# A change to a kernel

A Trainium2 kernel in Tile. Each change is traced through the code before it is run; then its result is given, and at the end why.

## The inputs

From the reference program:

~~~python
D_MODEL = 1024
BATCH = 1
SEQ = 256
DEPTH = 1
HEAD_DIM = 64
HEADS_PER_GROUP = 8
ATTN_GROUPS = ((128, 1), (512, 4), (2048, 16))
N_GROUPS = len(ATTN_GROUPS)
N_ATTN_HEADS = N_GROUPS * HEADS_PER_GROUP
ATTN_WIDTH = HEADS_PER_GROUP * HEAD_DIM
QKV_WIDTH = N_GROUPS * 3 * ATTN_WIDTH
BLOCK = 128
POOL_WINDOWS = (2, 4, 8, 16)
POOL_GROUPS = len(POOL_WINDOWS)
POOL_WIDTH = D_MODEL // 2
PGW = POOL_WIDTH // POOL_GROUPS
NUM_BUCKETS = 32
MAX_DISTANCE = 2048
EPS = 1e-6
SPLIT_SIZES = (QKV_WIDTH, ATTN_WIDTH, POOL_WIDTH, POOL_WIDTH, D_MODEL, D_MODEL)
SPLIT_POINTS = (QKV_WIDTH,
                QKV_WIDTH + ATTN_WIDTH,
                QKV_WIDTH + ATTN_WIDTH + POOL_WIDTH,
                QKV_WIDTH + ATTN_WIDTH + 2 * POOL_WIDTH,
                QKV_WIDTH + ATTN_WIDTH + 2 * POOL_WIDTH + D_MODEL)
IN_WIDTH = QKV_WIDTH + ATTN_WIDTH + 2 * POOL_WIDTH + 2 * D_MODEL
DEPTH_2 = 2
GRID_W = 64
CTX_LEN = 256
MIX_HALF = D_MODEL // 2
RET_HEADS = 4
def setup_inputs(seed=0):
    out = dict(first_inputs(seed))
    for name, value in second_inputs(seed + 1).items():
        if name != "x":
            out[name + "_2"] = value
    return out
def setup_inputs(seed=0):
    import zlib
    import numpy as np
    out = dict(_drawn_inputs(seed))
    spreads = {}
    factors = {'norm_g': 3.026,
     'b_ada': 8.0,
     'ev_gla_gk_b_2': 8.0,
     'ev_gla_norm_g_2': 28.425,
     'od_sink_2': 35.451}
    for name, (base, spread) in spreads.items():
        noise = np.random.default_rng([zlib.crc32(name.encode()), seed]).standard_normal(out[name].shape)
        drawn = base * np.exp(spread * noise) if base else spread * noise
        out[name] = __import__('jax').numpy.asarray(drawn.astype(out[name].dtype))
    for name, factor in factors.items():
        out[name] = (out[name] * factor).astype(out[name].dtype)
    return out
~~~

## The kernel

This version passes the check below. Parts that the changes do not touch are left out, as marked.

~~~python
import math
from contextlib import ExitStack, nullcontext
import numpy as np
import concourse.bass as bass
import concourse.tile as tile
from concourse import mybir
from concourse.masks import make_identity
F32 = mybir.dt.float32
F32R = mybir.dt.float32r
U32 = mybir.dt.uint32
AF = mybir.ActivationFunctionType
ALU = mybir.AluOpType
AX = mybir.AxisListType
PSUM = bass.MemoryType.PSUM
DRAM = bass.MemoryType.DRAM
P = 128
D = 1024
S = 256
KC = D // P
NEG = -1.0e30
EPS = 1e-6
def _consts():
# ... lines 23 to 48 left out
    same = (i[:, None] // 64) == (i[None, :] // 64)
# ... lines 50 to 53 left out
    half = 32
# ... lines 55 to 69 left out
    def __init__(self, *tiles):
        self.tiles = tiles
    def __getitem__(self, ix):
        p, k, *rest = ix
        i = (k.start if isinstance(k, slice) else k) // 4
        k = slice(k.start - 4 * i, k.stop - 4 * i) if isinstance(k, slice) else k - 4 * i
        return self.tiles[i][(p, k, *rest)]
def bcast_rows(ap, n=P):
    return bass.AP(tensor=ap.tensor, offset=ap.offset, ap=[[0, n]] + [list(x) for x in ap.ap][-1:])
def body(tc, a, cst, out):
    nc = tc.nc
    with ExitStack() as ctx:
        const = ctx.enter_context(tc.tile_pool(name="const", bufs=1))
        wpool = ctx.enter_context(tc.tile_pool(name="wpool", bufs=5))
        small = ctx.enter_context(tc.tile_pool(name="small", bufs=6))
        dram = ctx.enter_context(tc.tile_pool(name="dram", bufs=1, space=DRAM))
        psum = ctx.enter_context(tc.tile_pool(name="psum", bufs=8, space=PSUM))
        def bank(tag):
            return psum.tile([P, 512], F32, tag=tag, name=tag, bufs={"mm": 3, "S": 2, "T": 2, "O": 1}[tag])
        def split(hi, lo, src):
            nc.scalar.copy(hi, src)
            queued["split"] = nc.vector.tensor_sub(lo, src, hi.bitcast(F32)).ins
        fillers = []
        def fill(n):
            for _ in range(n):
                if fillers and next(fillers[0], "end") == "end":
                    fillers.pop(0)
        rate = [0]
        queued = {}
        def fill_behind():
            if rate[0] and queued:
                with tc.issue_after(queued["load"]), tc.issue_after(queued["lo"]):
                    fill(rate[0])
        def wload(src, k, n):
            raw = wpool.tile([P, 1024], F32, tag="raw", name="raw", bufs=4)
            queued["load"] = nc.sync.dma_start(raw.rearrange("p (k n) -> p k n", k=k), src).ins
            hi = wpool.tile([P, 1024], F32R, tag="whi", name="whi")
            lo = wpool.tile([P, 1024], F32R, tag="wlo", name="wlo")
            nc.scalar.copy(hi, raw)
            queued["lo"] = nc.vector.tensor_sub(lo, raw, hi.bitcast(F32)).ins
            return hi.rearrange("p (k n) -> p k n", k=k), lo.rearrange("p (k n) -> p k n", k=k)
        def w_a(w, col, nk=KC):
            ts = []
            for k0 in range(0, nk, 4):
                hi, lo = wload(w[k0 * P:(k0 + 4) * P, col:col + 256].rearrange("(k p) n -> p k n", p=P), 4, 256)
                ts += [(hi[:, k], lo[:, k]) for k in range(4)]
            fill_behind()
            return ts
        def w_b(w, col, nk=KC):
            ts = []
            for k0 in range(0, nk, 2):
                hi, lo = wload(w[k0 * P:(k0 + 2) * P, col:col + 512].rearrange("(k p) n -> p k n", p=P), 2, 512)
                ts += [(hi[:, k], lo[:, k]) for k in range(2)]
            fill_behind()
            return ts
        def mm3(o, lhs, rhs, first, last):
            (lh, ll), (rh, rl) = lhs, rhs
            nc.tensor.matmul(o, lh, rh, start=first, stop=False)
            nc.tensor.matmul(o, lh, rl, start=False, stop=False)
            queued["mm"] = nc.tensor.matmul(o, ll, rh, start=False, stop=last).ins
        def col_part(o, ws, j, xs_):
            for k, (wh, wl) in enumerate(ws):
                mm3(o, (wh[:, j * P:(j + 1) * P], wl[:, j * P:(j + 1) * P]), xs_[k], k == 0, k == len(ws) - 1)
        def gemm_a(w, col, xs_):
            ws = w_a(w, col, len(xs_))
            o = bank("mm").rearrange("p (j n) -> p j n", j=2)
            for j in range(2):
                col_part(o[:, j, :], ws, j, xs_)
            return o
        def gemm_b(ws, xh, xl, t):
            n = ws[0][0].shape[-1]
            o = bank("mm")[:, :n]
            for k, w in enumerate(ws):
                mm3(o, (xh[:, k, t * P:(t + 1) * P], xl[:, k, t * P:(t + 1) * P]), w, k == 0, k == len(ws) - 1)
            return o
        def ks(hi, lo, n, t0=0, t1=None):
            return [(hi[:, k, t0:t1], lo[:, k, t0:t1]) for k in range(n)]
        def halves(hi, lo):
            return ks(hi, lo, KC), ks(hi, lo, KC, 0, S), ks(hi, lo, KC, S, 512)
        ident = const.tile([P, P], F32, tag="ident", name="ident")
        neghalf = const.tile([P, 8], F32, tag="neghalf", name="neghalf")
        def transpose(o, i, n=P):
            return nc.tensor.transpose(o, i, ident[:n, :n])
        def rsqrt(v, n):
            y = small.tile([P, n], F32, tag="rs_y", name="rs_y")
            queued["rs"] = nc.gpsimd.tensor_tensor(y, v, neghalf[:, :n], op=ALU.pow).ins
            return y
        cv = const.tile([P, 3, KC], F32, tag="cv", name="cv")
# ... lines 158 to 160 left out
        cst_a = const.tile([P, KC, 32], F32, tag="cst_a", name="cst_a")
        cst_m = const.tile([P, KC, 32], F32, tag="cst_m", name="cst_m")
# ... lines 163 to 165 left out
        sel = const.tile([P, 2, 32], F32, tag="sel", name="sel")
# ... lines 167 to 171 left out
        xs = const.tile([P, 2, D], F32, tag="xs", name="xs")
        for t in range(2):
            nc.sync.dma_start(xs[:, t, :], a["x"][0, t * P:(t + 1) * P, :])
        main = ctx.enter_context(tc.tile_pool(name="main", bufs=1))
        slot = lambda tag, name, shape, dt=F32: main.tile(shape, dt, tag=tag, name=name)
        tmp = lambda shape, name: main.tile(shape, F32, tag="t2", name=name, bufs=4)
        b1 = ctx.enter_context(ExitStack())
        p1t = b1.enter_context(tc.tile_pool(name="p1t", bufs=2))
        def quad(pool, rpool, key, w, col, b, stat, vecs, n=512, rows=""):
            bias = pool.tile([P, n], F32, tag="mvb", name="mvb", bufs=1)
# ... lines 182 to 187 left out
            def product():
                k, raws_ = todo.pop(0)
                for j in range(4):
                    raw = raws_[j * n // 1024]
                    nc.tensor.matmul(acc[32 * j:32 * j + 32, :n], stat[:, k, :], raw[:, j * n % 1024:j * n % 1024 + n], start=k == 0, stop=k == KC - 1)
            for k in range(KC):
                raws_ = []
                for h in range(n // 256):
                    raw = pool.tile([P, 1024], F32, tag="mvraw", name="mvraw", bufs=4)
# ... lines 197 to 205 left out
            r = rpool.tile([P, n], F32, tag="R" + key, name="R" + key, bufs=1) if rpool else tmp([P, n], "R" + key)
            nc.vector.tensor_add(r, acc[:, :n], bias)
            R[key] = r
            if rows:
                rd = dram.tile([vecs, 4 * n], F32, tag="rd" + rows, name="rd" + rows)
# ... lines 211 to 214 left out
        def summed(pool, res, key, w, col, b, stat, vecs, rows=False, name="", accs=None):
            n = D // 4
            r = pool.tile([P, n], F32, tag="mvb", name="mvb", bufs=1)
            nc.gpsimd.memset(r, 0.0)
            for m in range(vecs):
                nc.gpsimd.dma_start(r[m::32, :], b[col:col + D].rearrange("(j n) -> j n", n=n))
            if not isinstance(accs, list):
                accs = [pool.tile([P, D], F32, tag=accs or "mva", name="mva", bufs=2) for _ in range(vecs)]
            wv = w.rearrange("(p k) n -> p k n", k=KC)
            for k in range(KC):
                raw = pool.tile([P, D], F32, tag="mvraw", name="mvraw", bufs=4 if pool is p1t else 3)
                nc.sync.dma_start(raw, wv[:, k, col:col + D])
                yield
                for m, acc in enumerate(accs):
                    if k:
                        nc.vector.scalar_tensor_tensor(acc, raw, stat[:, k, m:m + 1], acc, op0=ALU.mult, op1=ALU.add)
                    else:
                        nc.vector.tensor_scalar_mul(acc, raw, stat[:, k, m:m + 1])
            o = bank("O")
            for m, acc in enumerate(accs):
                for j in range(4):
                    nc.tensor.matmul(o[32 * j:32 * j + 32, :n], sel[:, m, :], acc[:, n * j:n * j + n], start=m == 0, stop=m == vecs - 1)
            nc.vector.tensor_add(r, o[:, :n], r)
            if rows:
                rd = dram.tile([vecs, D], F32, tag="rd" + key, name="rd" + key)
                for m in range(vecs):
                    nc.gpsimd.dma_start(rd[m].rearrange("(j n) -> j n", n=n), r[m::32, :])
                RD[key] = rd
            else:
                res[key] = to_cols(r, name + key, "O")
            yield
        def to_cols(r, name, tag="T"):
            pt = bank(tag)
            n = r.shape[-1] // P
            for c in range(n):
                transpose(pt[:, c * P:(c + 1) * P], r[:, c * P:(c + 1) * P])
            cols = const.tile([P, 4, n, 2], F32, tag=name, name=name)
            nc.vector.tensor_copy(cols, pt[:, :n * P].rearrange("p (c j r) -> p j c r", j=4, r=32)[:, :, :, 0:2])
            return cols.rearrange("p j c m -> p (j c) m")
        def to_rows(g, key, vec, at):
            nc.gpsimd.dma_start(g, bcast_rows(RD[key][vec, at:at + D]))
        def mod_cols(name, lng, lnb, sc, sh, vec):
            A = const.tile([P, KC], F32, tag=name + "A", name=name + "A")
            if lng is None:
                nc.vector.tensor_scalar_add(A, sc[:, :, vec], 1.0)
            else:
                nc.vector.scalar_tensor_tensor(A, sc[:, :, vec], 1.0, gcol[:, :, lng], op0=ALU.add, op1=ALU.mult)
            if lnb is None:
                return A, sh[:, :, vec]
            B = const.tile([P, KC], F32, tag=name + "B", name=name + "B")
            nc.vector.scalar_tensor_tensor(B, sc[:, :, vec], 1.0, gcol[:, :, lnb], op0=ALU.add, op1=ALU.mult)
            nc.vector.tensor_add(B, B, sh[:, :, vec])
            return A, B
        def modulate(z, cols, dst, t0):
            A, B = cols
            for c in range(0, KC, 4):
                pt = bank("T")
                hf = tmp([P, 4, P], "hf")
                for i in range(4):
                    transpose(pt[:, i * P:(i + 1) * P], z[:, (c + i) * P:(c + i + 1) * P])
                for i in range(4):
                    queued["hf"] = nc.scalar.activation(hf[:, i, :], pt[:, i * P:(i + 1) * P], AF.Identity, scale=A[:, c + i:c + i + 1],
                                                        bias=B[:, c + i:c + i + 1]).ins
                hi, lo = (t[:, c:c + 4, t0:t0 + P] for t in dst)
                nc.vector.tensor_copy(hi, hf)
                queued["mod"] = nc.vector.tensor_sub(lo, hf, hi.bitcast(F32)).ins
        def rms_rows(x, pool):
            sq = pool.tile([P, D], F32, tag="sq", name="sq")
            ss = small.tile([P, 1], F32, tag="ss", name="ss")
            nc.scalar.activation(sq, x, AF.Square, accum_out=ss)
            v = small.tile([P, 1], F32, tag="v", name="v")
            nc.vector.tensor_scalar(v, ss, 1.0 / D, EPS, op0=ALU.mult, op1=ALU.add)
            return rsqrt(v, 1)
        def ln_stats(r, half, st=None):
            st = st or small.tile([P, 2, 6], F32, tag="st", name="st")
            nc.vector.bn_stats(st[:, half, :], r[:, 512 * half:512 * half + 512])
            return st
        def ln_scale(st):
            mv = small.tile([P, 2], F32, tag="mvst", name="mvst")
            nc.vector.bn_aggr(mv, st.rearrange("p a b -> p (a b)"))
            v = small.tile([P, 1], F32, tag="v", name="v")
            nc.vector.tensor_scalar_add(v, mv[:, 1:2], 1e-5)
            return mv[:, 0:1], rsqrt(v, 1)
        def ln_norm(r, st):
            mu, rs = ln_scale(st)
            nc.vector.tensor_scalar(r, r, mu, rs, op0=ALU.subtract, op1=ALU.mult)
        R, RD = {}, {}
# ... lines 302 to 308 left out
        gcol = const.tile([P, KC, 11], F32, tag="gcol", name="gcol")
        def gains(srcs, at):
            rows = p1t.tile([32, D], F32, tag="sq", name="rows")
            nc.gpsimd.memset(rows, 0.0)
            n = 0
            for src in srcs:
                (nc.gpsimd if at else nc.scalar).dma_start(rows[n:n + src.shape[0], 0:src.shape[1]], src)
                n += src.shape[0]
            pr = bank("mm")
            for c in range(KC):
                transpose(pr[:, c * 32:(c + 1) * 32], rows[:, c * P:(c + 1) * P], 32)
            nc.vector.tensor_copy(gcol[:, :, at:at + n], pr[:, 0:256].rearrange("p (c r) -> p c r", r=32)[:, :, 0:n])
# ... lines 321 to 327 left out
        xTs = [p1t.tile([P, 512], F32, tag=t, name="xT") for t in ("B", "B", "pr", "pr")]
        for p in range(4):
            nc.scalar.copy(xTs[p], xT[p])
        rawt = lambda tag: [p1t.tile([P, D], F32, tag=tag, name=tag, bufs={"PT": 2, "mvraw": 4}[tag]) for _ in range(2)]
# ... lines 332 to 334 left out
        bias1 = p1t.tile([P, 512], F32, tag="mvb", name="mvb1", bufs=1)
# ... lines 336 to 356 left out
        A1 = const.tile([P, KC], F32, tag="A1", name="A1")
        w_in = a["w_in"][0]
        first = [bank(t) for t in ("mm", "mm", "mm", "T", "S", "S")]
        def features(p, half=None):
            cols = to_cols(shift_scale(p, half), "c_ada", "O")
            j0, j1 = (0, 2) if half is None else (half, half + 1)
            cs = slice(2 * p + j0, 2 * p + j1)
            nc.vector.scalar_tensor_tensor(A1[:, cs], cols[:, 2 + j0:2 + j1, 0], 1.0, gcol[:, cs, 0], op0=ALU.add, op1=ALU.mult)
            hf = tmp([P, 2, S], "hf")
            for i in range(j0, j1):
                queued["hf"] = nc.scalar.activation(hf[:, i, :], xTs[p][:, S * i:S * i + S], AF.Identity, scale=A1[:, 2 * p + i:2 * p + i + 1],
                                                    bias=cols[:, i, 0:1]).ins
            nc.vector.tensor_copy(hT[:, cs, :], hf[:, j0:j1])
            queued["mod"] = nc.vector.tensor_sub(hL[:, cs, :], hf[:, j0:j1], hT[:, cs, :].bitcast(F32)).ins
        def weights(p, us):
            with tc.issue_after(queued["hf"]), tc.issue_after(queued["mod"]):
                return [wload(w_in[256 * p:256 * p + 256, 512 * u:512 * u + 512].rearrange("(k p) n -> p k n", p=P), 2, 512) for u in us]
# ... lines 374 to 398 left out
        xk = ks(hT, hL, KC)
        with tc.issue_after(rs0):
            gains([a["final_g"].rearrange("(o n) -> o n", o=1), a["ln_g_2"].rearrange("a b n -> (a b) n"), a["ln_b_2"].rearrange("a b n -> (a b) n"), a["pool_scale"]], 1)
        nc.vector.tensor_scalar_mul(gcol[:, :, 10], gcol[:, :, 10], 0.5)
        sg = const.tile([P, 2, KC], F32, tag="sg", name="sg")
        nc.scalar.activation(sg, cv[:, 0:2, :], AF.Tanh, scale=0.5)
        nc.vector.scalar_tensor_tensor(sg, sg, 1.0, cv[:, 0:2, :], op0=ALU.add, op1=ALU.mult)
        for m in range(2):
            nc.vector.tensor_scalar_mul(cst_m[:, :, m], sg[:, m, :], 0.5)
        th = const.tile([P, 8], F32, tag="th", name="th")
        nc.gpsimd.dma_start(th, bcast_rows(a["ev_ret_theta_2"].rearrange("o d h -> o (d h)")))
        e_ = const.tile([P, 8], F32, tag="e_", name="e_")
        nc.scalar.activation(e_, th, AF.Exp)
        w_ = const.tile([P, 8], F32, tag="w_", name="w_")
# ... lines 413 to 415 left out
        w2 = const.tile([P, 8], F32, tag="w2", name="w2")
        nc.vector.tensor_mul(w2, w_, w_)
        ser = const.tile([P, 8], F32, tag="ser", name="ser")
# ... lines 419 to 424 left out
        ln_ = const.tile([P, 8], F32, tag="ln_", name="ln_")
        nc.scalar.activation(ln_, e_, AF.Ln, scale=-1.0, bias=1.0)
        big = const.tile([P, 8], F32, tag="big", name="big")
# ... lines 428 to 431 left out
        tabd = dram.tile([24, 384], F32, tag="tabd", name="tabd")
        for g in range(3):
# ... lines 434 to 439 left out
            nc.gpsimd.dma_start(tabd[8 * g:8 * g + 8, :], tab)
        w_mod, b_mod = a["w_mod_2"], a["b_mod_2"]
        m0 = {}
        def quadcols(key, col, n=512, rows=""):
            yield from quad(p1t, None, key, w_mod[0], col, b_mod[0], cst_m, 2, n, rows)
            m0[key] = to_cols(R[key], "m0" + key)
        fillers.append(summed(p1t, None, "g", wa, 2 * D, ba, cst_a, 1, True, accs="PT"))
        fillers.append(summed(p1t, m0, "sh1", w_mod[0], 0, b_mod[0], cst_m, 2, name="m0", accs="PT"))
        rate[0] = 1
        qT, kT = [], []
        vall = A0a[:, 0:3].rearrange("p g (t n) -> p g t n", t=2)
        for g in range(3):
            if g == 2:
                rate[0] = 2
            at = (h1a, h1a, h0a)[g], (0, 2, 0)[g]
            q_, k_ = part(at[0], at[1], 1), part(at[0], at[1] + 1, 1)
# ... lines 456 to 459 left out
            for i in range(2):
                o = gemm_a(w_in, 1536 * g + 512 + 256 * i, xk) if g else first[2 + i].rearrange("p (j n) -> p j n", j=2)
                nc.scalar.copy(k_[:, 2 * i:2 * i + 2, :], o)
            ws = w_b(w_in, 1536 * g + 1024) if g else None
            for t in range(2):
                nc.scalar.copy(vall[:, g, t, :], gemm_b(ws, hT, hL, t) if g else first[4 + t])
            qT.append(q_)
            kT.append(k_)
        def tanh1(o):
            e = tmp([P] + list(o.shape[1:]), "th")
            nc.scalar.activation(e, o, AF.Tanh, scale=0.5)
            return e
        def silu2(dst, o):
            nc.vector.scalar_tensor_tensor(dst, tanh1(o), 1.0, o, op0=ALU.add, op1=ALU.mult)
        for i in range(2):
            silu2(za[:, 2 * i:2 * i + 2, :], gemm_a(w_in, 4608 + 256 * i, xk))
        for i in range(2):
            nc.scalar.copy(u[:, 2 * i:2 * i + 2, :], gemm_a(w_in, 5120 + 256 * i, xk))
        nc.gpsimd.dma_start(pw, a["pool_w"][0].rearrange("g c e -> c g e"))
        nc.gpsimd.dma_start(icnt, cst["icnt"])
        prev = u
        for s in range(4):
            w_ = 1 << s
            cur = wsum if s == 3 else p1t.tile([P, 4, S], F32, tag="sq", name="wtmp")
# ... lines 484 to 491 left out
        spare = xs.rearrange("p t n -> p (t n)")
        yab = slot("h0b", "yab", [P, 2, 4, S], F32R)
        ya_h, ya_l = yab[:, 0], yab[:, 1]
        while fillers:
            fill(1)
        fillers.append(quadcols("b", 2 * D, rows="b0"))
        fillers.append(quadcols("sc2", 4 * D, D // 4))
        def attention(h2):
            Bs = []
            for e in range(2):
                B = spare[:, 768 * e:768 * e + 768].rearrange("p (g k) -> p g k", g=3) if h2 % 2 else p1t.tile([P, 3, 256], F32, tag="B", name="B", bufs=2)
                nc.gpsimd.dma_start(B, bass.AP(tensor=tabd.tensor, offset=tabd.offset + 384 * (2 * h2 + e), ap=[[1, P], [8 * 384, 3], [1, 256]]))
                Bs.append(B)
            PT = [p1t.tile([P, 3, 384], F32, tag="PT", name="PT") for _ in range(2)]
            for qt in range(2):
                nk = P * (qt + 1)
                parts = [(0, 3)] if qt == 0 else [(0, 2), (2, 3)]
                if qt:
                    prs = [p1t.tile([P, 3, 256], F32, tag="pr", name="pr") for _ in range(2)]
                else:
                    prs = [spare[:, 1536:1920], p1t.tile([P, 384], F32, tag="pr0", name="pr0", bufs=1)]
                    prs = [p.rearrange("p (g k) -> p g k", g=3) for p in prs]
                mins = [None, None]
                for g0, g1 in parts:
                    sv = [bank("S")[:, 0:(g1 - g0) * nk].rearrange("p (g k) -> p g k", g=g1 - g0) for _ in range(2)]
                    for g in range(g0, g1):
                        for e in range(2):
                            sl = slice(64 * e, 64 * e + 64)
                            nc.tensor.matmul(sv[e][:, g - g0, :], qT[g][sl, h2, qt * P:(qt + 1) * P], kT[g][sl, h2, 0:nk], start=True, stop=True)
                    for e in range(2):
                        m = small.tile([P, 1], F32, tag="m", name="m")
                        nc.vector.tensor_tensor_reduce(out=prs[e][:, g0:g1, 0:nk], in0=sv[e], in1=Bs[e][:, g0:g1, 256 - nk:256], scale=-1.0,
                                                       scalar=3.0e38 if mins[e] is None else mins[e], op0=ALU.add, op1=ALU.min, accum_out=m)
                        mins[e] = m
                fill(3)
                for e in range(2):
                    pv = prs[e][:, :, 0:nk]
                    den = small.tile([P, 1], F32, tag="den", name="den")
                    nc.scalar.activation(pv, pv, AF.Exp, scale=-1.0, bias=mins[e], accum_out=den)
                    nc.vector.reciprocal(den, den)
                    nc.vector.tensor_scalar_mul(pv, pv, den)
                    for kt in range(qt + 1):
                        tp = bank("T")
                        for g in range(3):
                            transpose(tp[:, g * P:(g + 1) * P], prs[e][:, g, kt * P:(kt + 1) * P])
                        at = P * (qt + kt)
                        nc.scalar.copy(PT[e][:, :, at:at + P], tp[:, 0:384].rearrange("p (g q) -> p g q", g=3))
            o = bank("mm")
            for g in range(3):
                for kt in range(2):
                    for e in range(2):
                        h = 2 * h2 + e
                        nc.tensor.matmul(o[64 * e:64 * e + 64, kt * P:S], vall[:, g, kt, 64 * h:64 * h + 64],
                                         PT[e][:, g, 0:256] if kt == 0 else PT[e][:, g, 256:384], start=(g, kt) == (0, 0), stop=(g, kt) == (2, 1))
            ya = tmp([P, S], "ya")
            for t in range(2):
                tok = slice(t * P, (t + 1) * P)
                nc.vector.scalar_tensor_tensor(ya[:, tok], o[:, tok][:, ::-1], 0.5, za[:, h2, tok], op0=ALU.mult, op1=ALU.mult)
            split(ya_h[:, h2, :], ya_l[:, h2, :], ya)
        for h2 in range(4):
            attention(h2)
        for t in range(2):
            nc.sync.dma_start(xs[:, t, :], a["x"][0, t * P:(t + 1) * P, :])
        fillers.append(summed(p1t, m0, "sc1", w_mod[0], D, b_mod[0], cst_m, 2, name="m0", accs="PT"))
        rate[0] = 1
        yp_h = p1t.tile([P, 4, S], F32R, tag="sq", name="yp_h")
        yp_l = p1t.tile([P, 4, S], F32R, tag="sq", name="yp_l")
        for i in range(2):
# ... lines 560 to 566 left out
            split(yp_h[:, 2 * i:2 * i + 2, :], yp_l[:, 2 * i:2 * i + 2, :], zp)
        mg = slot("h1", "mg", [P, 2, KC, S], F32R)
        mg_h, mg_l = mg[:, 0], mg[:, 1]
        for i in range(4):
            ms = []
            for b, wb, ys in ((1, a["w_pool_br"][0], (yp_h, yp_l)), (0, a["w_attn_br"][0], (ya_h, ya_l))):
                e = tanh1(gemm_a(w_in, 6144 + 1024 * b + 256 * i, xk))
                o = gemm_a(wb, 256 * i, ks(*ys, 4))
                nc.vector.scalar_tensor_tensor(e, e, 1.0, o, op0=ALU.add, op1=ALU.mult)
                ms.append(e)
            nc.vector.tensor_add(ms[0], ms[0], ms[1])
            split(mg_h[:, 2 * i:2 * i + 2, :], mg_l[:, 2 * i:2 * i + 2, :], ms[0])
        fill(100)
        to_rows(gate, "g", 0, 0)
        alpha = 4.0 ** 0.25
        hH, hL = (slot(t, "h" + t, [P, KC, 512], F32R) for t in ("A0", "A1"))
        yr, yg = slot("h0", "yr", [P, 4, 512]), slot("h0b", "yg", [P, 4, 512])
        xc = yr.rearrange("p (t u) n -> p t (u n)", t=2)
        for t in range(2):
            nc.sync.dma_start(xc[:, t, :], a["ctx_2"][0, t * P:(t + 1) * P, :])
        cc = mod_cols("c0a", None, None, m0["sc1"], m0["sh1"], 1)
        cx = mod_cols("x0a", 1, None, m0["sc1"], m0["sh1"], 0)
        for t in range(2):
            modulate(xc[:, t, :], cc, (hH, hL), t * P)
        for half in range(2):
# ... lines 592 to 601 left out
        for t in range(2):
            modulate(xs[:, t, :], cx, (hH, hL), S + t * P)
        vx = slot("h1", "vx", [P, 8, 512])
        vb = vx[:, 0:4]
        hk, hkc, hkx = halves(hH, hL)
        evw = a["ev_w_in_2"][0]
        lr = ctx.enter_context(ExitStack())
        p2r = lr.enter_context(tc.tile_pool(name="p2r", bufs=1, reuse_waits="tile"))
        qa = p2r.tile([P, 2, 512], F32, tag="qa", name="qa")
        ka = p2r.tile([P, 2, 512], F32, tag="ka", name="ka")
        ws = w_a(evw, 0), w_a(evw, 256)
        rate[0] = 0
        os_ = [[bank("mm"), bank("mm")], [bank("S"), bank("S")]]
        for xk_, t0 in ((hkc, 0), (hkx, S)):
            for i in range(2):
                for j in range(2):
                    col_part(os_[i][j][:, t0:t0 + S], ws[i], j, xk_)
        for j in range(2):
            nc.scalar.copy(qa[:, j, :], os_[0][j])
            nc.scalar.activation(ka[:, j, :], os_[1][j], AF.Copy, scale=0.125)
        va = yg
        ws = w_b(evw, 512)
        for T in range(4):
            nc.scalar.copy(va[:, T, :], gemm_b(ws, hH, hL, T))
        fg = p2r.tile([P, D], F32, tag="fg", name="fg")
        nc.gpsimd.dma_start(fg, bcast_rows(a["final_g"]))
        with tc.issue_after(queued["mod"]):
            for t in range(2):
                nc.vector.tensor_mul(xs[:, t, :], xs[:, t, :], fg)
        dpn = p2r.tile([P, 2, 384], F32, tag="dpn", name="dpn")
        nc.gpsimd.dma_start(dpn, cst["dpn"])
        tq = p2r.tile([P, 2, S], F32, tag="tq", name="tq")
        nc.gpsimd.dma_start(tq, cst["tq"])
        sdec = p2r.tile([P, 2, 2], F32, tag="sdec", name="sdec")
        nc.gpsimd.dma_start(sdec, cst["sdec"])
        lgc = ser
        lgp = p2r.tile([P, 2, 2], F32, tag="lgp", name="lgp")
        lv = lgc.rearrange("p (d c e) -> p d c e", d=2, c=2)
        for e in range(2):
            nc.vector.tensor_copy(lgp[64 * e:64 * e + 64], lv[64 * e:64 * e + 64, :, :, e])
        with tc.issue_after(queued["mod"]):
            W = p2r.tile([P, 4, 384], F32, tag="W", name="W")
            for h in range(4):
                nc.vector.tensor_scalar_mul(W[:, h, :], dpn[:, 1, :], lgc[:, 4 + h:5 + h])
                nc.vector.scalar_tensor_tensor(W[:, h, :], dpn[:, 0, :], lgc[:, h:h + 1], W[:, h, :], op0=ALU.mult, op1=ALU.add)
            nc.scalar.activation(W, W, AF.Exp)
            decs = p2r.tile([P, 2, 8], F32, tag="decs", name="decs")
            for i in range(2):
# ... lines 650 to 652 left out
        def head_norm(y, o, first):
# ... lines 654 to 656 left out
            ss = small.tile([P, n], F32, tag="ss8", name="ss8")
# ... lines 658 to 665 left out
        qd = p2r.tile([P, 2, 2, S], F32, tag="qd", name="qd")
# ... lines 667 to 670 left out
        s0 = p2r.tile([P, 2, 2, P], F32, tag="s0", name="s0")
        kws = []
        for i in range(2):
# ... lines 674 to 676 left out
            kw = p2r.tile([P, 2, 4, 64], F32, tag="kw", name="kw", bufs=2)
            for d in range(2):
                nc.vector.tensor_mul(kw[:, d], tp[:, 0:256].rearrange("p (h n) -> p h n", h=4),
                                     decs[:, i, 4 * d:4 * d + 4].unsqueeze(2).to_broadcast([P, 4, 64]))
            kws.append(kw)
        s0v = bank("O").rearrange("p (d c n) -> p d c n", d=2, c=2)
        for d in range(2):
            for c in range(2):
                for i in range(2):
                    for e in range(2):
                        h = 2 * c + e
                        nc.tensor.matmul(s0v[64 * e:64 * e + 64, d, c, :], kws[i][:, d, h, :], va[:, i, P * h:P * h + P],
                                         start=i == 0, stop=i == 1)
        nc.scalar.copy(s0, s0v)
        def retention(st):
            sm_ = [None] * 4
# ... lines 693 to 722 left out
        p2g = lg.enter_context(tc.tile_pool(name="p2g", bufs=1, reuse_waits="tile"))
        lrT = p2g.tile([P, 512], F32, tag="g", name="lrT", bufs=9)
# ... lines 725 to 728 left out
        tri = p2g.tile([P, 4, P], F32, tag="tri", name="tri")
        nc.gpsimd.dma_start(tri, cst["tri"])
        msk = p2g.tile([P, 2, P], F32, tag="msk", name="msk")
        nc.gpsimd.dma_start(msk, cst["msk"])
        gkw = p2g.tile([P, 4, 2, 64], F32, tag="g", name="gkw", bufs=9)
        nc.gpsimd.memset(gkw[96:128], 0.0)
        gkb = p2g.tile([P, 4, 2, 64], F32, tag="g", name="gkb", bufs=9)
# ... lines 736 to 739 left out
        gng = p2g.tile([P, 1], F32, tag="gng", name="gng")
        nc.gpsimd.dma_start(gng, a["ev_gla_norm_g_2"].rearrange("o n -> n o"))
        ST = p2g.tile([P, 8, 512], F32, tag="ST", name="ST")
# ... lines 743 to 745 left out
        for T in range(4):
# ... lines 747 to 753 left out
            nc.scalar.activation(lf, lf, AF.Exp, scale=-1.0)
            las.append((lf, la, zb))
        nc.scalar.activation(vx[:, 4:8], vx[:, 4:8], AF.Ln, bias=1.0)
        for lf, _, zb in las:
            nc.vector.scalar_tensor_tensor(lf, zb, 0.0, lf, op0=ALU.min, op1=ALU.subtract)
        ws = w_b(evw, 2048)
        for T in range(4):
            nc.scalar.copy(vb[:, T, :], gemm_b(ws, hH, hL, T))
        qkb = slot("qkb", "qkb", [P, 8, 512])
        qb, kb = qkb[:, 0:4], qkb[:, 4:8]
# ... lines 764 to 775 left out
        def gla_tile(T):
# ... lines 777 to 782 left out
            E = p2g.tile([P, 4, P], F32, tag="g", name="gqd", bufs=9)
            Ei = p2g.tile([P, 4, P], F32, tag="g", name="Ei", bufs=9)
            nc.scalar.activation(E, bp, AF.Exp)
            nc.scalar.activation(Ei, bp, AF.Exp, scale=-1.0)
            dec = small.tile([P, 4, 2], F32, tag="dec", name="dec", bufs=4)
# ... lines 788 to 795 left out
            ke = p2g.tile([P, 4, 2, 64], F32, tag="g", name="ke", bufs=9)
# ... lines 797 to 807 left out
            sm = p2g.tile([P, 4, P], F32, tag="g", name="gsm", bufs=9)
# ... lines 809 to 822 left out
        def chain(n, d):
            m = (n + 1 if n < 7 else None) if d == 0 else nxt.get(n)
            if m is None or n == (0, 3)[d]:
                return
            sl = slice(64 * d, 64 * d + 64)
            for h in range(4):
                hs = slice(P * h, P * h + P)
                nc.vector.scalar_tensor_tensor(ST[sl, m, hs], ST[sl, n, hs], decT[n // 2][sl, h, n % 2:n % 2 + 1], ST[sl, m, hs], op0=ALU.mult, op1=ALU.add)
        def gla_out(T):
            o = bank("OS"[T % 2])
            for h in range(4):
                hs = slice(P * h, P * h + P)
                nc.tensor.matmul(o[:, hs], sms[T][:, h, :], vb[:, T, hs], start=h == 0, stop=False, skip_group_check=True)
                for r in range(2):
                    nc.tensor.matmul(o[64 * r:64 * r + 64, hs], qds[T][:, h, 64 * r:64 * r + 64], ST[:, 2 * T + r, hs], start=False, stop=True, skip_group_check=True)
            head_norm(yg[:, T, :].rearrange("p (h n) -> p h n", h=4), o.rearrange("p (h n) -> p h n", h=4), True)
# ... lines 839 to 847 left out
        for y, col in ((yr, 1024), (yg, 2560)):
            ws = w_b(evw, col)
            for T in range(4):
                o = gemm_b(ws, hH, hL, T)
                e = p2g.tile([P, 512], F32, tag="sg2", name="sg2", bufs=3)
# ... lines 853 to 855 left out
        yH = p2g.tile([P, KC, 512], F32R, tag="ST", name="yH")
# ... lines 857 to 873 left out
        to_rows(gx, "b0", 0, 0)
        def resid(T):
            return xc[:, T, :] if T < 2 else xs[:, T - 2, :]
        def gate_add(y, o, T, hs):
            tm = tmp([P, 512], "tm")
            nc.vector.tensor_mul(tm, o, (gc, gx)[T // 2][:, hs])
            nc.vector.tensor_add(y[:, T, hs], y[:, T, hs], tm)
# ... lines 881 to 894 left out
        def new_resid(T, z, lnr):
            nc.vector.tensor_mul(resid(T), z, lnr[0])
            nc.vector.tensor_add(resid(T), resid(T), lnr[1])
        def ln_rows(t, idx):
            nc.gpsimd.dma_start(t[0], bcast_rows(a["ln_g_2"][idx]))
            nc.gpsimd.dma_start(t[1], bcast_rows(a["ln_b_2"][idx]))
            return t
        def mlp(layer, Ts, xks, y, pool, mid, late, norm, after):
            n = len(Ts) * P
            w1, w2 = a["mlp_w1_2"][layer], a["mlp_w2_2"][layer]
            for g in range(8):
                if g == 3:
                    rate[0] = 3
                fx = (main, pool)[g % 2].tile([P, 8, n], F32R, tag=("qkb", "fx")[g % 2], name="fx")
                fh, fl = fx[:, 0:4], fx[:, 4:8]
                if layer and g < 1:
                    ws = w_b(w1, 512 * g)
                    for i in range(2):
                        o = gemm_b(ws, *h2, i)
                        f = pool.tile([P, 512], F32, tag="f", name="f", bufs=2)
# ... lines 915 to 929 left out
                for i in range(0 if layer and g < 1 else 2):
                    if g:
                        ws = w_a(w1, 512 * g + 256 * i)
                    for j in range(2):
# ... lines 934 to 938 left out
                        f = pool.tile([P, n], F32, tag="f", name="f", bufs=2)
                        nc.scalar.activation(f, o, AF.Relu)
                        nc.scalar.activation(f, f, AF.Square)
                        split(fh[:, 2 * i + j, :], fl[:, 2 * i + j, :], f)
                with tc.issue_after(queued["split"]):
                    late(g)
                if g == 0:
                    rate[0] = 2
                if g < 7:
                    for half in range(2):
# ... lines 949 to 957 left out
                for T in Ts:
                    nc.vector.tensor_mul(y[:, T, :], y[:, T, :], (gc, gx)[T // 2])
                    nc.vector.scalar_tensor_tensor(y[:, T, :], resid(T), alpha, y[:, T, :], op0=ALU.mult, op1=ALU.add)
                ws = [w_b(w2[512 * g:512 * g + 512, :], 512 * half, 4) for half in range(2)]
                sts, ends = {}, []
                def products(T, half):
                    with tc.issue_after(ends[-2]) if len(ends) > 1 else nullcontext():
                        o = gemm_b(ws[half], fh, fl, Ts.index(T))
                    ends.append(queued["mm"])
                    gate_add(y, o, T, slice(512 * half, 512 * half + 512))
                def normed(T):
                    norm(y[:, T, :], ln_stats(y[:, T, :], 1, ln_stats(y[:, T, :], 0)))
# ... lines 970 to 973 left out
                if len(Ts) > 2:
# ... lines 975 to 978 left out
                    for T in Ts[:2]:
                        products(T, 1)
                    with tc.issue_after(queued["mod"]):
                        normed(0)
                        normed(1)
                    after(0)
        def new_h(name):
            return Cat(*(slot(t, name + t, [P, 4, 512], F32R) for t in ("h0", "h0b"))), slot("h1", name + "l", [P, KC, 512], F32R)
        ctx_first = lambda h: (((slice(0, S), halves(*h)[1]), (slice(S, 512), halves(*h)[2])), halves(*h)[0])
        r0 = slot("A0", "r0", [P, 4, D])
        cc = mod_cols("c0b", 2, 6, m0["sc2"], m0["b"][:, 8:16], 1)
        cx = mod_cols("x0b", 2, 6, m0["sc2"], m0["b"][:, 8:16], 0)
        h1 = new_h("hB")
        mod0 = lambda T: modulate(r0[:, T, :], (cc, cx)[T // 2], h1, P * T)
        proj_out(r0, a["ev_w_out_2"][0], yH, yL, range(4), mod0)
        lg.close()
        lm = ctx.enter_context(ExitStack())
        pm = lm.enter_context(tc.tile_pool(name="pm", bufs=1, reuse_waits="tile"))
        mod1 = {}
        fillers.append(summed(pm, None, "ga2_0", w_mod[0], 5 * D, b_mod[0], cst_m, 2, True))
        for i, key in enumerate(("sh1", "sc1", "ga1", "sh2", "sc2", "ga2")):
            fillers.append(summed(pm, mod1, key, w_mod[1], D * i, b_mod[1], cst_m, 2 if i < 2 else 1, i % 3 == 2))
        lnr = ln_rows([pm.tile([P, D], F32, tag="lnr", name="lnr0", bufs=2) for _ in range(2)], (0, 0))
        todo = [3]
        def mid0():
            if todo:
                mod0(todo.pop())
        def late0(g):
            for T in range(4) if g == 0 else [g - 2] if 1 < g < 6 else []:
                if g:
                    new_resid(T, resid(T), lnr)
                else:
                    nc.scalar.copy(resid(T), r0[:, T, :])
            if g == 4:
                to_rows(gc, "ga2_0", 1, 0)
                to_rows(gx, "ga2_0", 0, 0)
        y0 = slot("A0", "y0", [P, 4, D])
        rate[0] = 0
        def after0(T):
            if "h" not in mod1:
                fill(100)
                mod1["h"] = new_h("hC")
                mod1["cc"] = mod_cols("c0a", 3, 7, mod1["sc1"], mod1["sh1"], 1)
                mod1["cx"] = mod_cols("x0a", 3, 7, mod1["sc1"], mod1["sh1"], 0)
            modulate(y0[:, T, :], (mod1["cc"], mod1["cx"])[T // 2], mod1["h"], P * T)
            if T == 3:
                with tc.issue_after(queued["hf"]):
                    for t in (2, 3):
                        nc.scalar.copy(resid(t), y0[:, t, :])
        mlp(0, [0, 1, 2, 3], ctx_first(h1), y0, pm, mid0, late0, ln_norm, after0)
        lm.close()
        l1 = ctx.enter_context(ExitStack())
        p4 = l1.enter_context(tc.tile_pool(name="p4", bufs=1, reuse_waits="tile"))
        h, hc, hx = halves(*mod1["h"])
        wq = a["od_w_qkv_2"][0]
        rope = p4.tile([P, 2, S], F32, tag="rope", name="rope")
        nc.gpsimd.dma_start(rope, cst["rope"])
        wm = p4.tile([P, 2, 512], F32, tag="wm", name="wm")
        nc.gpsimd.dma_start(wm, cst["wm"])
        sink = p4.tile([P, 2, 16], F32, tag="sink", name="sink")
# ... lines 1039 to 1041 left out
        def rot(dst, src, n, scale):
            s_ = p4.tile([P, n, S], F32, tag="rots", name="rots", bufs=2)
            nc.scalar.activation(dst, src, AF.Copy, scale=scale)
            nc.vector.stream_shuffle(s_, dst, swap)
            nc.vector.tensor_mul(s_, s_, rope[:, 1:2, :].to_broadcast([P, n, S]))
            nc.vector.tensor_mul(dst, dst, rope[:, 0:1, :].to_broadcast([P, n, S]))
            nc.vector.tensor_add(dst, dst, s_)
        qs_ = xc[:, 0].rearrange("p (b e n) -> p b e n", b=2, n=S)
        Q2 = p4.tile([P, 2, 2, 2, S], F32R, tag="PT", name="Q2")
        aHL = slot("qkb", "aHL", [P, 2 * KC, S], F32R)
        aH, aL = aHL[:, 0:KC], aHL[:, KC:2 * KC]
        sides = [(e, slice(64 * e, 64 * e + 64), slice(64 - 64 * e, 128 - 64 * e)) for e in range(2)]
        def rot_q(kv):
            b = kv % 2
            q = qs_[:, b]
            rot(q, gemm_a(wq, 256 * kv, hx), 2, 0.125)
            r = main.tile([P, 2, S], F32R, tag="t2", name="qr", bufs=4)
            nc.scalar.copy(r, q)
            return r
        def put_q(kv, r):
            b = kv % 2
            q = qs_[:, b]
            for e, nat, oth in sides:
                nc.sync.dma_start(Q2[oth, b, e].bitcast(F32), r[nat].bitcast(F32))
                nc.vector.tensor_sub(Q2[nat, b, e], q[nat], r[nat].bitcast(F32))
        kT = gc.rearrange("p (j n) -> p j n", j=2)
        vN = p4.tile([P, 4, 256], F32, tag="vN", name="vN")
        wk, wv = w_a(wq, 1024), w_a(wq, 1280)
        kb_ = [bank("mm"), bank("mm")]
        KK = slot("A0", "KK", [P, 2, 2, 2, 512], F32R)
        for half, xk_ in ((1, hx), (0, hc)):
            hs = slice(S * half, S * half + S)
            for j in range(2):
                col_part(kb_[j][:, hs], wk, j, xk_)
                if half:
                    rot(kT[:, j:j + 1, hs], kb_[j][:, hs].unsqueeze(1), 1, 1.0)
                else:
                    nc.scalar.copy(kT[:, j, hs], kb_[j][:, hs])
            for T in (2 * half, 2 * half + 1):
                nc.scalar.copy(vN[:, T, :], gemm_b(wv, *mod1["h"], T))
            if half:
                modulate(y0[:, 1, :], mod1["cc"], mod1["h"], P)
                put_q(0, rot_q(0))
            for e, nat, oth in sides:
                nc.scalar.copy(KK[nat, 0, :, e, hs], kT[nat, :, hs])
                nc.vector.tensor_sub(KK[nat, 1, :, e, hs], kT[nat, :, hs], KK[nat, 0, :, e, hs].bitcast(F32))
                nc.sync.dma_start(KK[oth, :, :, e, hs].bitcast(F32), KK[nat, :, :, e, hs].bitcast(F32))
        to_rows(gx, "ga1", 0, 0)
        def window(kv, c, qt):
            qs = slice(P * qt, P * qt + P)
            sp = [bank("S"), bank("S")]
            for e in range(2):
                for part in range(2):
                    queued["qk"] = nc.tensor.matmul(sp[e], Q2[:, kv % 2, e, c % 2, qs], KK[:, part, kv // 2, kv % 2, :], start=part == 0, stop=part == 1).ins
            m = small.tile([P, 2], F32, tag="m2", name="m2")
            den = small.tile([P, 2], F32, tag="den2", name="den2")
            es = small.tile([P, 2], F32, tag="es2", name="es2")
            prs = []
            for e in range(2):
                pr_ = p4.tile([P, 512], F32, tag="pr", name="pr", bufs=4)
# ... lines 1102 to 1104 left out
                nc.scalar.activation(es[:, e:e + 1], m[:, e:e + 1], AF.Exp, bias=sink[:, 0, 2 * c + e:2 * c + e + 1])
                prs.append(pr_)
            nc.vector.tensor_add(den, den, es)
            nc.vector.reciprocal(den, den)
            PT = p4.tile([P, 2, 4, P], F32, tag="pT", name="PT", bufs=2)
            for e in range(2):
# ... lines 1111 to 1115 left out
                for kt in range(4):
                    transpose(tp[:, kt * P:(kt + 1) * P], prs[e][:, kt * P:(kt + 1) * P])
                nc.scalar.copy(PT[:, e], tp.rearrange("p (k q) -> p k q", k=4))
            op = bank("O")
            for kt in range(4):
# ... lines 1121 to 1123 left out
        lnr = ln_rows([p4.tile([P, D], F32, tag="lnr", name="lnrr", bufs=2) for _ in range(2)], (0, 1))
        put_q(1, rot_q(1))
        for kv in range(4):
            cs = (2 * kv, 2 * kv + 1)
            for n, (c, qt) in enumerate([(c, qt) for c in cs for qt in range(2)] if kv < 3 else [(c, qt) for qt in range(2) for c in cs]):
                window(kv, c, qt)
                if n == 0 and kv < 2:
                    with tc.issue_after(queued["qk"]):
                        r = rot_q(kv + 2)
            if kv < 2:
                put_q(kv + 2, r)
            if kv in (1, 2):
                with tc.issue_after(queued["split"]):
                    new_resid(kv + 1, resid(kv + 1), lnr)
        r1 = slot("A0", "r1", [P, 4, D])
        cx = mod_cols("x0b", 4, 8, mod1["sc2"], mod1["sh2"], 0)
        h2 = new_h("hD")
        mod2 = lambda T: modulate(r1[:, T, :], cx, h2, P * (T - 2))
        proj_out(r1, a["od_w_out_2"][0], aH, aL, (2, 3), mod2)
        l1.close()
        lz = ctx.enter_context(ExitStack())
        pz = lz.enter_context(tc.tile_pool(name="pz", bufs=1, reuse_waits="tile"))
        mod2(3)
        lnr = ln_rows([pz.tile([P, D], F32, tag="lnr", name="lnr2", bufs=2) for _ in range(2)], (1, 0))
        lnr1 = lnr
        def late1(g):
            for T in (2, 3) if g == 0 else [g] if g in (2, 3) else []:
                if g:
                    new_resid(T, resid(T), lnr1)
                else:
                    nc.scalar.copy(resid(T), r1[:, T, :])
        lnr = ln_rows([pz.tile([P, D], F32, tag="lnr3", name="lnr3", bufs=2) for _ in range(2)], (1, 1))
        to_rows(gx, "ga2", 0, 0)
        y1 = slot("A0", "y1", [P, 4, D])
        done = []
        def norm1(y, st):
            mu, rs = ln_scale(st)
            T = len(done)
            for half in range(2):
                hs = slice(512 * half, 512 * half + 512)
                nc.vector.scalar_tensor_tensor(y[:, hs], y[:, hs], mu, lnr[0][:, hs], op0=ALU.subtract, op1=ALU.mult)
                nc.vector.scalar_tensor_tensor(y[:, hs], y[:, hs], rs, lnr[1][:, hs], op0=ALU.mult, op1=ALU.add)
                (nc.sync, nc.scalar)[half].dma_start(out[0, T * P:(T + 1) * P, hs], y[:, hs])
            done.append(T)
        hk = ks(*h2, KC, 0, S)
        mlp(1, [2, 3], (((slice(0, S), hk),), hk), y1, pz, lambda: None, late1, norm1, lambda T: None)
_NAMES = ["x", "c", "norm_g", "w_ada", "b_ada", "w_in", "pool_w", "pool_scale", "w_attn_br", "w_pool_br", "w_out", "rel_bias",
          "final_g", "c_2", "ctx_2", "c_ctx_2", "w_mod_2", "b_mod_2", "ln_g_2", "ln_b_2", "mlp_w1_2", "mlp_w2_2", "ev_w_in_2",
          "ev_ret_theta_2", "ev_gla_gk_w_2", "ev_gla_gk_b_2", "ev_gla_norm_g_2", "ev_w_out_2", "od_w_qkv_2", "od_sink_2", "od_w_out_2"]
def kernel(**inputs):
# ... lines 1174 to 1177 left out
    for name in _NAMES:
        v = np.ascontiguousarray(inputs[name])
        arrays[f"in_{name}_dram"] = v
        a[name] = nc.dram_tensor(f"in_{name}_dram", v.shape, mybir.dt.from_np(v.dtype), kind="ExternalInput").ap()
    for name, v in _consts().items():
        arrays[f"cst_{name}_dram"] = v
        cst[name] = nc.dram_tensor(f"cst_{name}_dram", v.shape, mybir.dt.from_np(v.dtype), kind="ExternalInput").ap()
    out = nc.dram_tensor("out_0_dram", (1, S, D), F32, kind="ExternalOutput").ap()
    with tile.TileContext(nc, schedule_with_timeline_sim=True) as tc:
        body(tc, a, cst, out)
    r = run_bass_kernel_spmd(nc, [arrays], core_ids=[0])
    return r.results[0]["out_0_dram"]
~~~

## The check

Each version is built for the chip and then run in the instruction-level simulator with its race detector on. The run must end, and the outputs must be finite and agree with the reference within bounds. A version can fail by a data race, a semaphore race, a deadlock, NaN or inf, wrong values, a read of memory that it has not written, or a refusal by the build. The simulator fills memory that was never written with NaN and refuses most reads of bytes that still belong to an earlier tile. Tile gives a tile its slot at its first write; tiles of one tag take their slots in the order in which the code first writes them, while other ready work may be reordered; a deadlock over slots is found when the kernel is built.

## Change 1, to the kernel above

~~~diff
--- before.py
+++ after.py
@@ -495,7 +495,6 @@
         while fillers:
             fill(1)
         fillers.append(quadcols("b", 2 * D, rows="b0"))
-        fillers.append(quadcols("sc2", 4 * D, D // 4))
         def attention(h2):
             Bs = []
             for e in range(2):
@@ -610,7 +609,6 @@
         qa = p2r.tile([P, 2, 512], F32, tag="qa", name="qa")
         ka = p2r.tile([P, 2, 512], F32, tag="ka", name="ka")
         ws = w_a(evw, 0), w_a(evw, 256)
-        rate[0] = 0
         os_ = [[bank("mm"), bank("mm")], [bank("S"), bank("S")]]
         for xk_, t0 in ((hkc, 0), (hkx, S)):
             for i in range(2):
@@ -619,6 +617,11 @@
         for j in range(2):
             nc.scalar.copy(qa[:, j, :], os_[0][j])
             nc.scalar.activation(ka[:, j, :], os_[1][j], AF.Copy, scale=0.125)
+        sums = slot("qkb", "mva", [P, 2, D])
+        fillers.append(summed(p2r, m0, "sc2", w_mod[0], 4 * D, b_mod[0], cst_m, 2, name="m0", accs=[sums[:, 0], sums[:, 1]]))
+        rate[0] = 0
+        with tc.issue_after(queued["mod"]):
+            fill(6)
         va = yg
         ws = w_b(evw, 512)
         for T in range(4):
@@ -640,6 +643,7 @@
         for e in range(2):
             nc.vector.tensor_copy(lgp[64 * e:64 * e + 64], lv[64 * e:64 * e + 64, :, :, e])
         with tc.issue_after(queued["mod"]):
+            fill(100)
             W = p2r.tile([P, 4, 384], F32, tag="W", name="W")
             for h in range(4):
                 nc.vector.tensor_scalar_mul(W[:, h, :], dpn[:, 1, :], lgc[:, 4 + h:5 + h])
@@ -1008,7 +1012,8 @@
                 if g:
                     new_resid(T, resid(T), lnr)
                 else:
-                    nc.scalar.copy(resid(T), r0[:, T, :])
+                    with tc.issue_after(queued["hf"]):
+                        nc.scalar.copy(resid(T), r0[:, T, :])
             if g == 4:
                 to_rows(gc, "ga2_0", 1, 0)
                 to_rows(gx, "ga2_0", 0, 0)
@@ -1077,11 +1082,12 @@
                     rot(kT[:, j:j + 1, hs], kb_[j][:, hs].unsqueeze(1), 1, 1.0)
                 else:
                     nc.scalar.copy(kT[:, j, hs], kb_[j][:, hs])
+            if half:
+                put_q(0, rot_q(0))
             for T in (2 * half, 2 * half + 1):
                 nc.scalar.copy(vN[:, T, :], gemm_b(wv, *mod1["h"], T))
             if half:
                 modulate(y0[:, 1, :], mod1["cc"], mod1["h"], P)
-                put_q(0, rot_q(0))
             for e, nat, oth in sides:
                 nc.scalar.copy(KK[nat, 0, :, e, hs], kT[nat, :, hs])
                 nc.vector.tensor_sub(KK[nat, 1, :, e, hs], kT[nat, :, hs], KK[nat, 0, :, e, hs].bitcast(F32))
@@ -1151,7 +1157,8 @@
                 if g:
                     new_resid(T, resid(T), lnr1)
                 else:
-                    nc.scalar.copy(resid(T), r1[:, T, :])
+                    with tc.issue_after(queued["hf"]):
+                        nc.scalar.copy(resid(T), r1[:, T, :])
         lnr = ln_rows([pz.tile([P, D], F32, tag="lnr3", name="lnr3", bufs=2) for _ in range(2)], (1, 1))
         to_rows(gx, "ga2", 0, 0)
         y1 = slot("A0", "y1", [P, 4, D])
~~~

### Trace

1. The hunks in order.
 - (a) `quadcols("sc2", ...)` leaves the filler list: p1t tags `mvb` and `mvraw`, one `t2` tile, and the const tile `m0sc2`.
 - (b) `rate[0] = 0` moves below the q/k products of the even layer.
 - (c) `sums`, [P, 2, D] = 8 KiB per partition, takes main tag `qkb`. A `summed` filler in p2r makes `sc2`, with p2r tags `mvb` (1 KiB) and `mvraw` (3 x 4 KiB) and bank `O`. Six steps run.
 - (d) `fill(100)` runs before `W`.
 - (e) The residual copies in `late0` gain an edge behind `queued["hf"]`.
 - (f) `put_q(0, rot_q(0))` moves ahead of the vN products and of `modulate(y0[:, 1, :], ...)`. It takes slots of tags `whi`, `wlo`, `raw`, `mm`, `rots`, `PT` through `Q2`, and `t2` through `qr`.
 - (g) `late1` gets the same edge as (e).

2. Hunks (a) and (c): who writes `m0["sc2"]` before its read? The reader is `mod_cols("c0b", 2, 6, m0["sc2"], ...)`. `summed` ends with `res[key] = to_cols(r, name + key, "O")`, where name is "m0" and res is m0. Here r is 256 wide, so n = 2 and the result is [P, 8, 2]. Chunk j, block c is columns 256j + 128c, index 2j + c, the order the reader needs. This is filled by `fill(100)` long before `c0b`. Closed.

3. Filler count. `fill(100)` after the merge loop empties the list, so `summed` is first. Trip 1 issues memset, two bias DMAs and the raw DMA for k = 0. Trip 6 issues the products for k = 4 and the DMA for k = 5. `fill(100)` issues the products for k = 5, the DMAs and products for k = 6 and 7, then the sums. k = 0 writes both accumulators whole with `tensor_scalar_mul`, so `sums` is written before it is read. The raw DMA for k = 3 waits for the products of k = 0, which follow only an earlier `mod` instruction. No cycle here.

4. Bank `O`, one buffer. `o` is read by `nc.vector.tensor_add(r, o[:, :n], r)`, then `to_cols` takes the bank, then `s0v` does. Each release precedes the next first write. The accumulators are SBUF fp32 on VectorE and the matmul writes PSUM, both legal. `qkb` is next written after w_b 2048, behind the reads of `sums`. p2r grows by 13 KiB; main tiles are left out, so the SBUF total cannot be formed. With one filler fewer, `b` is still drained by the 8 calls of `fill(3)` or later by `fill(100)`.

5. Hunks (e) and (g): can the edge point forward? `queued["hf"]` is the last ScalarE activation traced by `modulate` before the copy. It precedes the copy and needs nothing the copy writes. The surrounding `split` edge is on VectorE. Closed as to cycles.

6. Hunk (f), slots of weights. `wpool` has bufs=5 for `whi` and `wlo`. `w_a(wq, 1024)` calls `wload` for k0 = 0 and 4, two slots; `w_a(wq, 1280)` takes two more. Four of five are held. Both sets are used again in the half 0 trip, by `col_part(kb_[j][:, hs], wk, j, xk_)` and `gemm_b(wv, *mod1["h"], T)`.
 `rot_q(0)` calls `gemm_a(wq, 0, hx)`, two more tiles: the first takes slot five and the second is the sixth live tile. The first cannot be freed alone, since j = 1 needs k = 0..3 again after j = 0 has used k = 4..7, which lie in the sixth tile. So wk or wv must release a slot first.

7. Does the old order need that too? Yes: six tiles against five slots holds in both versions. There the scheduler can bring forward the half 0 products of wk, whose banks `kb_` are already held. Those products read `hc`, tokens 0 to 255, which include the P..2P columns written by `modulate(y0[:, 1, :], mod1["cc"], mod1["h"], P)`. In the old order this modulate is traced before `rot_q(0)`, so all its slots come before those of `rot_q` and it completes freely. The wk products then run and the slots return.

8. Can the modulate be brought forward in the new order? It takes `hf = tmp([P, 4, P], "hf")`, which is main tag `t2`, bufs=4. `rot_q` takes `main.tile([P, 2, S], F32R, tag="t2", name="qr", bufs=4)`, first written by `nc.scalar.copy(r, q)`. Tiles of one tag are first written in code order, and `qr` now comes before both `hf` tiles. So `hf` cannot be written until `qr` is, even with free slots.

9. The chain: `qr` is written after `rot`, which needs all of the q product. That product needs the sixth `whi` tile. Its slot needs the last read of wk or wv. The last reads of wk are half 0 products that read token tile 1 of `h`. That token tile is written from `hf`. `hf` waits for `qr`. The chain closes on itself.

10. Could wv free a slot instead? Its last reads are `gemm_b` for T = 0 and 1 in half 0. T = 1 reads the same token tile. Besides, each `gemm_b` takes `bank("mm")` behind the q product's bank in the same tag. That bank is read by `rot` only once the q product is complete, and with `kb_` holding two of three `mm` banks none is free. The vN products of T = 2 and 3 in half 1 are stuck behind it as well. No other release of `whi` exists: earlier weights are finished. An earlier write of token tile 1 in hidden `mlp` lines would not help, since half 0 depends on the latest traced write.

11. Weighing. The new `sums` accumulators close by the `qkb` order and the full k = 0 write. The `hf` edges point backwards. The moved `rot_q(0)` forms a cycle over `whi` slots and the write order of `t2`, on every schedule, and slot deadlocks are found at the build. The expected outcome is a deadlock; an SBUF overflow in p2r remains a small unformed alternative.

Verdict before the run: it deadlocks (chance of passing: 6 in 100).

### Result

The version deadlocked.

~~~text
DeadlockException: Deadlock detected!
Tile whi_8630 (needed by I-8632, InstTensorCopy from kernel.py::108) is waiting for a slot of tag 'whi' (without tag= or offset=, a tile's tag is its name) of pool 'wpool' (bufs=5); all of that tag's slots are held by whi_8537, whi_8543, whi_8549, whi_8555, whi_8624.
Tile mm_8695 (needed by I-8696, InstMatmult from kernel.py::127) is waiting for a slot of tag 'mm' (without tag= or offset=, a tile's tag is its name) of pool 'psum' (bufs=3); all of that tag's slots are held by mm_8559, mm_8560, mm_8634.
Tile raw_9014 (needed by I-9015, InstDMACopy from kernel.py::105) is waiting for a slot of tag 'raw' (without tag= or offset=, a tile's tag is its name) of pool 'wpool' (bufs=4); all of that tag's slots are held by raw_8628, raw_8890, raw_8896, raw_9008.
If the tiles on a line above must be live at the same time, raise bufs= for their tag or give some of them another tag.
  line 1193, in kernel: with tile.TileContext(nc, schedule_with_timeline_sim=True) as tc:
~~~

## Trying a fix

Steps 6 to 9 found this cycle. Slots whi_8537 to whi_8555 are wk and wv, whi_8624 and whi_8630 are rot_q(0)'s pair, and mm_8634 is its bank. The repair must put modulate's `hf` tiles ahead of `qr`, keeping the query move ahead of vN.

~~~diff
--- before.py
+++ after.py
@@ -1084,9 +1084,8 @@
                     nc.scalar.copy(kT[:, j, hs], kb_[j][:, hs])
             if half:
+                modulate(y0[:, 1, :], mod1["cc"], mod1["h"], P)
                 put_q(0, rot_q(0))
             for T in (2 * half, 2 * half + 1):
                 nc.scalar.copy(vN[:, T, :], gemm_b(wv, *mod1["h"], T))
-            if half:
-                modulate(y0[:, 1, :], mod1["cc"], mod1["h"], P)
             for e, nat, oth in sides:
                 nc.scalar.copy(KK[nat, 0, :, e, hs], kT[nat, :, hs])
~~~

With `hf` first in `t2`, token tile 1 no longer waits for `qr`. The half 0 products of wk need no new bank, so they can run and release two `whi` slots; the query product then completes and frees its `mm` bank for vN. No tile is added. The remaining risks are the SBUF total with 13 KiB more in p2r, which left-out lines hide, and a later fault that this deadlock masked; both look small. Chance of passing: 86 in 100.

The patched version passed the check.

The pass confirms that this order builds and that the p2r growth fits; it shows neither the `t2` link directly nor hunks (a) to (e) and (g) alone, and the patched version was not run on a chip. The patch cures the fault, giving up only the query product's place ahead of the modulate. "The repair must put modulate's `hf` tiles ahead of `qr`" is too strong: a separate tag for `qr` would also break that link.

## Why change 1 failed

The rule is Tile's slot order: tiles of one tag are first written in code order, so a free `t2` slot does not let `hf` pass `qr`. A weight slot returns only after its last read, and for `wk` and `wv` that read needs what the modulate writes. Before the change the modulate stood ahead of `rot_q(0)`, which left the half 0 products of `wk` free to run and return slots.

On a chip. The build stops while the instructions are being ordered, so no program exists and nothing reaches a chip.

The trace in hindsight. The verdict before the run was right. Step 6 decided it by counting six `whi` tiles against five slots, and steps 8 and 9 closed the cycle through `qr` and `hf` on tag `t2`. The message confirms the full `whi` and `mm` tags; it does not name `t2`, so that link rests on the code and the first-write order.

Step 3 is false in part: "which follow only an earlier `mod` instruction". The k = 0 products also need their raw DMA and the `qkb` slot for `sums`; no cycle follows.

Step 4 left the SBUF total open, with main tiles in left-out lines. The patched version keeps that 13 KiB growth and the added `hf` edges and passes, so those doubts are settled for the check.

To carry over. When a block that loads weights is moved ahead of a producer, count the live tiles of the weight tag against its `bufs`, then check whether the reads that would free a slot depend on that producer, and whether the producer can still run first or must itself wait for the moved block, for example through a tag whose tiles must be first written in code order.
